# A change to a kernel

A Trainium2 kernel in Tile. Each change is traced through the code before it is run; then its result is given, and at the end why.

## The inputs

From the reference program:

~~~python
D_MODEL = 2048
BATCH = 1
SEQ = 512
DEPTH = 2
MIX_WIDTH = 2048
CONV_WIDTH = 1024
CONV_KERNEL = 31
MOBA_HEADS = 8
MOBA_HEAD_DIM = 128
MOBA_WIDTH = MOBA_HEADS * MOBA_HEAD_DIM
MOBA_BLOCK = 256
MOBA_TOPK = 3
MOBA_QCHUNK = 32
EVEN_IN = 3 * CONV_WIDTH + 4 * MOBA_WIDTH
DSA_HEADS = 16
DSA_HEAD_DIM = 128
DSA_WIDTH = DSA_HEADS * DSA_HEAD_DIM
Q_LORA = 512
KV_LORA = 256
IDX_HEADS = 16
IDX_DIM = 64
DSA_TOPK_MAX = 256
DSA_QCHUNK = 128
ODD_IN = Q_LORA + KV_LORA + IDX_DIM + IDX_HEADS + DSA_WIDTH
N_EVEN = (DEPTH + 1) // 2
N_ODD = DEPTH // 2
EPS = 1e-6
kernel_name = 'hybrid_conformer_moba_dsa_block'
_drawn_inputs = setup_inputs
def setup_inputs(seed: int = 0) -> dict:
    key = jax.random.key(seed)
    ks = jax.random.split(key, 24)
    f32 = jnp.float32
    out_mult = (2.0 * DEPTH) ** -0.5
    def w(k, shape, fan_in, mult=1.0):
        return jax.random.normal(k, shape, f32) * (mult * fan_in ** -0.5)
    def gain(k, shape):
        return 1.0 + 0.02 * jax.random.normal(k, shape, f32)
    def bias(k, shape):
        return 0.02 * jax.random.normal(k, shape, f32)
    return {
        'x': jax.random.normal(ks[0], (BATCH, SEQ, D_MODEL), f32),
        'even_norm': gain(ks[1], (N_EVEN, D_MODEL)),
        'even_w_in': w(ks[2], (N_EVEN, D_MODEL, EVEN_IN), D_MODEL),
        'even_b_glu': bias(ks[3], (N_EVEN, 2 * CONV_WIDTH)),
        'even_w_dw': w(ks[4], (N_EVEN, CONV_KERNEL, CONV_WIDTH), CONV_KERNEL),
        'even_b_dw': bias(ks[5], (N_EVEN, CONV_WIDTH)),
        'even_conv_ln_g': gain(ks[6], (N_EVEN, CONV_WIDTH)),
        'even_conv_ln_b': bias(ks[7], (N_EVEN, CONV_WIDTH)),
        'even_w_pw': w(ks[8], (N_EVEN, CONV_WIDTH, CONV_WIDTH), CONV_WIDTH),
        'even_b_pw': bias(ks[9], (N_EVEN, CONV_WIDTH)),
        'even_w_out': w(ks[10], (N_EVEN, MIX_WIDTH, D_MODEL), MIX_WIDTH, out_mult),
        'odd_norm': gain(ks[11], (N_ODD, D_MODEL)),
        'odd_w_in': w(ks[12], (N_ODD, D_MODEL, ODD_IN), D_MODEL),
        'odd_q_norm': gain(ks[13], (N_ODD, Q_LORA)),
        'odd_w_qb': w(ks[14], (N_ODD, Q_LORA, DSA_WIDTH), Q_LORA),
        'odd_kv_norm': gain(ks[15], (N_ODD, KV_LORA)),
        'odd_w_uk': w(ks[16], (N_ODD, DSA_HEADS, DSA_HEAD_DIM, KV_LORA), DSA_HEAD_DIM),
        'odd_w_uv': w(ks[17], (N_ODD, DSA_HEADS, KV_LORA, DSA_HEAD_DIM), KV_LORA),
        'odd_w_iq': w(ks[18], (N_ODD, Q_LORA, IDX_HEADS * IDX_DIM), Q_LORA),
        'odd_ik_ln_g': gain(ks[19], (N_ODD, IDX_DIM)),
        'odd_ik_ln_b': bias(ks[20], (N_ODD, IDX_DIM)),
        'odd_w_out': w(ks[21], (N_ODD, DSA_WIDTH, D_MODEL), DSA_WIDTH, out_mult),
        'final_norm': gain(ks[22], (D_MODEL,)),
    }
def setup_inputs(seed=0):
    import zlib
    import numpy as np
    out = dict(_drawn_inputs(seed))
    spreads = {}
    factors = {'even_norm': 8.0,
     'even_b_glu': 8.0,
     'even_b_dw': 8.0,
     'even_conv_ln_g': 8.0,
     'even_conv_ln_b': 8.0,
     'even_b_pw': 8.0,
     'odd_norm': 6.607,
     'odd_q_norm': 8.0,
     'odd_kv_norm': 8.0,
     'odd_ik_ln_g': 8.0,
     'odd_ik_ln_b': 8.0,
     'final_norm': 2.824}
    for name, (base, spread) in spreads.items():
        noise = np.random.default_rng([zlib.crc32(name.encode()), seed]).standard_normal(out[name].shape)
        drawn = base * np.exp(spread * noise) if base else spread * noise
        out[name] = jnp.asarray(drawn.astype(out[name].dtype))
    for name, factor in factors.items():
        out[name] = (out[name] * factor).astype(out[name].dtype)
    return out
~~~

## The kernel

This version passes the check below.

~~~python
from contextlib import ExitStack
import concourse.bass as bass
import concourse.tile as tile
from concourse import mybir
F32 = mybir.dt.float32
F32R = mybir.dt.float32r
I32 = mybir.dt.int32
AF = mybir.ActivationFunctionType
OP = mybir.AluOpType
PSUM = bass.MemoryType.PSUM
DRAM = bass.MemoryType.DRAM
P = 128
T = 512
NT = T // P
DM = 2048
KC = DM // P
CW = 1024
NCW = CW // P
TAPS = 31
HE = 8
HO = 16
HI = 16
DI = 64
KTOP = 128
TKP = 4.0
GI = 4
PIECE = 512
EPS = 1e-6
SCALE = 128.0 ** -0.5
IWS = 1.0 / 32.0
BIG = 3.0e38
OUT = -3.4e38
CUT = -3.3e38
def f32(ap):
    return ap.bitcast(F32)
class Builder:
    def __init__(self, tc, ctx, d, out):
        self.tc = tc
        self.nc = tc.nc
        self.d = d
        self.out = out
        self.t = 30.0
        p = lambda name, **k: ctx.enter_context(tc.tile_pool(name=name, bufs=1, **k))
        self.sb = p("sb")
        self.ps = p("ps", space=PSUM)
        self.dr = p("dr", space=DRAM)
        self.n = 0
        self.marks = []
    def at(self, t):
        self.tc.cur_priority = int(1000 * max(t, 1.0))
    def name(self, s):
        self.n += 1
        return f"{s}_{self.n}"
    BUFS = dict(A1=16, A2=16, G=8, Y=16, T=8, C=8, tmp=4, p=2, wr=4, wh=3, wl=3, u=4, pt=8, row=2, col=24, m8=6)
    def s(self, tag, shape=(P, T), dt=F32):
        return self.sb.tile(list(shape), dt, tag=tag, name=self.name(tag), bufs=self.BUFS[tag])
    PB = dict(g=2, s=2, x=3, o=1)
    def psum(self, tag):
        return self.ps.tile([P, 512], F32, tag="ps" + tag, name=self.name("ps" + tag), bufs=self.PB[tag])
    def const(self, name, shape, dt=F32):
        return self.sb.tile(list(shape), dt, tag="k_" + name, name=name, bufs=1)
    def mm3(self, ps, lh, ll, rh, rl, start, stop, first=False):
        mm = self.nc.tensor.matmul
        if first:
            mm(ps, lh, rh, start=start, stop=False)
            mm(ps, lh, rl, start=False, stop=False)
            return mm(ps, ll, rh, start=False, stop=stop)
        i = mm(ps, lh, rl, start=start, stop=False)
        mm(ps, ll, rh, start=False, stop=False)
        mm(ps, lh, rh, start=False, stop=stop)
        return i
    def split(self, src, th, tl, scale=None):
        nc = self.nc
        if scale is None:
            i = nc.scalar.activation(th, src, AF.Copy)
            nc.vector.tensor_tensor(tl, src, f32(th), op=OP.subtract)
        else:
            i = nc.scalar.activation(th, src, AF.Copy, scale=scale)
            nc.vector.scalar_tensor_tensor(tl, src, scale, f32(th), op0=OP.mult, op1=OP.subtract)
        return getattr(i, "ins", i)
    LEAD = 8.0
    def weights(self, dram, t, tags=("wr", "wh", "wl"), queue=None):
        n = dram.shape[-1]
        self.at(t - self.LEAD)
        raw = self.s(tags[0], (P, PIECE))
        wh = self.s(tags[1], (P, PIECE), F32R)
        wl = self.s(tags[2], (P, PIECE), F32R)
        (queue or self.nc.sync).dma_start(raw[:, :n], dram)
        self.split(raw[:, :n], wh[:, :n], wl[:, :n])
        return wh, wl
    STEP = 0.65
    def gemm(self, dram, xs, m=P, tag="g", n=T):
        nk = len(xs)
        ps = self.psum(tag)
        t0 = self.t
        per = PIECE // P
        cuts = list(range(0, nk, per)) + [nk]
        for k0, k1 in zip(cuts, cuts[1:]):
            nkk = k1 - k0
            wh, wl = self.weights(dram[:, k0 * m:(k0 + nkk) * m], t0 + self.STEP * k0)
            for k in range(nkk):
                self.at(t0 + self.STEP * (k0 + k))
                xh, xl = xs[k0 + k]
                i = self.mm3(ps[:m, :n], wh[:, k * m:(k + 1) * m], wl[:, k * m:(k + 1) * m], xh, xl,
                         k0 + k == 0, k0 + k == nk - 1)
                if k0 + k == 0:
                    self.marks.append((i.ins.name, t0))
        self.t = t0 + self.STEP * nk
        self.at(self.t)
        return ps
    XSTEP = 2.0
    def gemm_three(self, drams):
        ps = [self.psum(t) for t in "gsx"]
        t0 = self.t
        cuts = (0, 1, 2, 4, 8, 12, 16)
        for k0, k1 in zip(cuts, cuts[1:]):
            w = [self.weights(dram[:, k0 * P:k1 * P], t0 + self.XSTEP * k0 if k0 else 9.5, ("C", "T", "pt"),
                              self.nc.scalar if k0 == 0 and i else None) for i, dram in enumerate(drams)]
            for k in range(k0, k1):
                self.at(t0 + self.XSTEP * k)
                xh, xl = self.xs[k]
                for i, (wh, wl) in enumerate(w):
                    ws = slice((k - k0) * P, (k - k0 + 1) * P)
                    self.mm3(ps[i], wh[:, ws], wl[:, ws], xh, xl, k == 0, k == KC - 1, first=k < 2)
        self.t = t0 + 33
        return ps
    def colsum(self, src, rows=P, m=P, at=lambda o: None, tag="u"):
        sh, sl = self.s(tag, dt=F32R)[:rows], self.s(tag, dt=F32R)[:rows]
        self.split(src[:rows], sh, sl)
        at(2)
        ps = self.psum("o")
        for i, a in enumerate((sl, sh)):
            self.nc.tensor.matmul(ps[:m, :], self.one[:rows, :m], a, start=i == 0, stop=i == 1)
        return ps[:m, :]
    def rms(self, dst, sq, n, rows=P, t=None, gap=1.0):
        nc = self.nc
        at = (lambda o: None) if t is None else (lambda o: self.at(t + gap * o))
        at(0)
        ps = self.colsum(sq, rows, rows, at)
        at(4)
        v, y = self.s("u")[:rows, :T], self.s("u")[:rows, :T]
        dst = dst[:rows]
        nc.vector.tensor_scalar(v, ps, 1.0 / n, EPS, op0=OP.mult, op1=OP.add)
        nc.scalar.activation(y, v, AF.Abs_reciprocal_sqrt)
        nc.vector.tensor_tensor(dst, y, y, op=OP.mult)
        nc.vector.scalar_tensor_tensor(dst, dst, -0.5, v, op0=OP.mult, op1=OP.mult)
        nc.vector.scalar_tensor_tensor(dst, dst, 1.5, y, op0=OP.add, op1=OP.mult)
        return None if t is None else t + 11
    def inv_rms(self, dst, sq, n, rows=P, t=None, cs=range(NT), gap=1.0, col=None):
        nc = self.nc
        at = (lambda o: None) if t is None else (lambda o: self.at(t + gap * o))
        at(0)
        sq = sq if isinstance(sq, list) else [sq]
        m = len(cs)
        ps = self.psum("o")
        for i, c in enumerate(cs):
            for j, a in enumerate(sq):
                nc.tensor.matmul(ps[:, i:i + 1], a[:rows, c * P:(c + 1) * P], self.ones[:rows, 0:1],
                                 start=j == 0, stop=j == len(sq) - 1)
        at(2)
        v, y = [self.s("m8", (P, 8))[:, :m] for _ in range(2)]
        r = self.s("m8", (P, 8))[:, :m] if col is None else col
        nc.vector.tensor_scalar(v, ps[:, :m], 1.0 / n, EPS, op0=OP.mult, op1=OP.add)
        nc.scalar.activation(y, v, AF.Sqrt)
        nc.vector.reciprocal(y, y)
        nc.vector.tensor_tensor(r, y, y, op=OP.mult)
        nc.vector.scalar_tensor_tensor(r, r, -0.5, v, op0=OP.mult, op1=OP.mult)
        nc.vector.scalar_tensor_tensor(r, r, 1.5, y, op0=OP.add, op1=OP.mult)
        dg = self.s("u")
        at(6)
        for i in range(m):
            nc.vector.tensor_scalar(dg[:, i * P:(i + 1) * P], self.ident, r[:, i:i + 1], None, op0=OP.mult)
        at(9)
        ps = self.psum("o")
        nc.tensor.matmul(ps[:, :m * P], self.ones, dg[:, :m * P], start=True, stop=True)
        if dst is None:
            return ps
        nc.scalar.activation(dst, ps, AF.Copy)
        return None if t is None else t + 11
    def attention(self, q, k, v, bias, ts, tt, tv, ptag="p"):
        nc = self.nc
        px = []
        for c in range(NT):
            w = P * (c + 1)
            self.at(ts(c))
            ps = self.psum("s")
            cs = slice(c * P, (c + 1) * P)
            self.mm3(ps[:, :w], q[0][:, cs], q[1][:, cs], k[0][:, :w], k[1][:, :w], True, True)
            p = self.s(ptag)
            mn, sm = self.s("col", (P, 1)), self.s("col", (P, 1))
            nc.vector.tensor_tensor_reduce(out=p[:, :w], in0=ps[:, :w], in1=bias(c), scale=1.0, scalar=-OUT,
                                           op0=OP.add, op1=OP.min, accum_out=mn)
            nc.scalar.activation(p[:, :w], p[:, :w], AF.Exp, bias=mn, scale=-1.0, accum_out=sm)
            nc.vector.reciprocal(sm, sm)
            nc.vector.tensor_scalar(p[:, :w], p[:, :w], sm, None, op0=OP.mult)
            self.at(tt(c))
            if c == 0:
                px = [self.psum("x") for _ in range(3)]
            for j in range(c + 1):
                b, o = BLOCK[j]
                o += (c - j) * P
                nc.tensor.transpose(px[b][:, o:o + P], p[:, j * P:(j + 1) * P], self.ident)
        parts = []
        for b in (0, 1):
            ph, pl = self.s("pt", dt=F32R), self.s("pt", dt=F32R)
            self.split(px[b], ph, pl)
            parts.append((ph, pl))
        hl = self.s("pt", dt=F32R)
        self.split(px[2][:, :256], hl[:, :256], hl[:, 256:])
        parts.append((hl[:, :256], hl[:, 256:]))
        self.at(tv)
        po = self.psum("o")
        for j in range(NT):
            b, o = BLOCK[j]
            vh, vl = v(j)
            n = T - j * P
            self.mm3(po[:, j * P:], vh, vl, parts[b][0][:, o:o + n], parts[b][1][:, o:o + n], j == 0, j == NT - 1)
        return po
    def setup(self):
        nc, d = self.nc, self.d
        self.at(0)
        idle = self.s("u", dt=F32R)
        nc.vector.memset(f32(idle), 0.0)
        warm = self.s("m8", (P, 8))
        nc.scalar.activation(warm, f32(idle[:, :8]), AF.Copy)
        ps = self.psum("o")
        for i in range(7):
            nc.tensor.matmul(ps, idle[:, :P], idle, start=True, stop=True)
        jp = self.s("tmp", (P, P), I32)
        nc.gpsimd.iota(jp, pattern=[[1, P]], base=0, channel_multiplier=-1)
        self.ident = self.const("ident", (P, P))
        nc.vector.tensor_scalar(self.ident, jp, 0.0, None, op0=OP.is_equal)
        self.cmask = self.const("cmask", (P, T))
        nc.vector.memset(self.cmask, 0.0)
        nc.vector.tensor_scalar(self.cmask[:, T - P:], jp, 0.0, BIG, op0=OP.is_gt, op1=OP.mult)
        self.ones = self.const("ones", (P, P))
        nc.vector.memset(self.ones, 1.0)
        self.one = self.const("one", (P, P), F32R)
        nc.scalar.activation(self.one, self.ones, AF.Copy)
        self.zero_pad = None
        self.cst = self.const("cst", (P, d["cst"].shape[-1]))
        self.xg = self.const("xg", (P, KC))
        self.at(0.5)
        nc.scalar.dma_start(self.xg, d["xg"])
        self.at(30)
        nc.sync.dma_start(self.cst, d["cst"])
        self.r = self.const("r", (P, T))
        self.rcol = self.const("rcol", (P, NT))
    def c(self, key, i=0, rows=P):
        o = COLS[key] + i
        return self.cst[:rows, o:o + 1]
    def load_x(self):
        nc, d = self.nc, self.d
        self.xs = []
        raw = []
        acc = self.s("row")
        for k in range(KC):
            self.at(12 + self.XSTEP * k if k else 1)
            x = self.s("Y")
            nc.sync.dma_start(x, d["xT"][:, k, :])
            tag = "A1" if k < 8 else "A2"
            xh, xl = self.s(tag, dt=F32R), self.s(tag, dt=F32R)
            last = self.split(x, xh, xl, self.xg[:, k:k + 1])
            self.xs.append((xh, xl))
            raw.append(x)
        with self.tc.issue_after(last):
            for k in range(KC):
                self.at(40 + 0.6 * k)
                sq = acc if k == 0 else self.s("tmp")
                nc.scalar.activation(sq, raw[k], AF.Square)
                if k:
                    nc.vector.tensor_tensor(acc, acc, sq, op=OP.add)
        self.inv_rms(self.r, acc, DM, t=54, col=self.rcol)
        self.at(self.t)
    def conv_in(self):
        nc, d = self.nc, self.d
        self.cy, self.ag = [], []
        self.t = 20.0
        for n in range(NCW):
            if n == 0:
                pg, pv, pa = self.gemm_three([d["w_in"][m * NCW] for m in (1, 0, 2)])
                self.at(self.t)
            else:
                pg = self.gemm(d["w_in"][NCW + n], self.xs, tag="x" if n == 1 else "g")
            sg = self.s("tmp")
            nc.vector.tensor_tensor(sg, pg, self.r, op=OP.mult)
            nc.scalar.activation(sg, sg, AF.Sigmoid, bias=self.c("b_glu", NCW + n))
            if n:
                pv = self.gemm(d["w_in"][n], self.xs, tag="x" if n == 1 else "g")
            va = self.s("tmp")
            nc.vector.tensor_tensor(va, pv, self.r, op=OP.mult)
            u = self.s("u", (P, TAPS - 1 + T))
            nc.vector.memset(u[:, :TAPS - 1], 0.0)
            nc.vector.scalar_tensor_tensor(u[:, TAPS - 1:], va, self.c("b_glu", n), sg, op0=OP.add, op1=OP.mult)
            if n:
                pa = self.gemm(d["w_in"][2 * NCW + n], self.xs)
            g = self.s("G")
            nc.vector.tensor_tensor(g, pa, self.r, op=OP.mult)
            nc.scalar.activation(g, g, AF.Silu)
            keep = self.dr.tile([P, T], F32, tag=f"ag_{n}", name=f"ag_{n}", bufs=1)
            nc.sync.dma_start(keep, g)
            self.ag.append(keep)
            y = self.s("C")
            for i in range(TAPS):
                self.at(self.t + 10 + 1.6 * i)
                if i == 0:
                    nc.vector.tensor_scalar(y, u[:, :T], self.c("w_dw", n * TAPS), self.c("b_dw", n),
                                            op0=OP.mult, op1=OP.add)
                else:
                    nc.vector.scalar_tensor_tensor(y, u[:, i:i + T], self.c("w_dw", n * TAPS + i), y,
                                                   op0=OP.mult, op1=OP.add)
            self.cy.append(y)
    def conv_norm(self):
        nc = self.nc
        def step():
            nonlocal t
            t += 1.6
            self.at(t)
        t = self.t
        acc = self.s("row")
        for n in range(1, NCW):
            step()
            nc.vector.tensor_tensor(acc, self.cy[0] if n == 1 else acc, self.cy[n], op=OP.add)
        mu = self.s("row")
        t += 2
        self.at(t)
        nc.scalar.activation(mu, self.colsum(acc), AF.Copy, scale=1.0 / CW)
        yield
        t = self.t
        for n in range(NCW):
            step()
            nc.vector.tensor_tensor(self.cy[n], self.cy[n], mu, op=OP.subtract)
        acc = self.s("row")
        for n in range(NCW):
            self.at(t - 8 + n)
            sq = self.s("u") if n else acc
            nc.scalar.activation(sq, self.cy[n], AF.Square)
            if n:
                step()
                nc.vector.tensor_tensor(acc, acc, sq, op=OP.add)
        rs = self.s("row")
        self.rms(rs, acc, CW, t=t)
        yield
        t = self.t
        for n in range(NCW):
            step()
            nc.vector.tensor_tensor(self.cy[n], self.cy[n], rs, op=OP.mult)
        for n in range(NCW):
            self.at(t + 0.1 * n + n // 4 * 8)
            nc.scalar.activation(self.cy[n], self.cy[n], AF.Silu, scale=self.c("ln_g", n), bias=self.c("ln_b", n))
        yield
    def values(self, g, tags=("gg", "xx")):
        out = []
        for b in range(2):
            t0 = self.t
            ps = [self.psum(tag) for tag in tags[b]]
            for k in range(KC):
                wh, wl = self.weights(self.d["w_v"][g, k], t0 + 1.3 * k)
                self.at(t0 + 1.3 * k)
                xh, xl = self.xs[k]
                for i in range(2):
                    cs = slice((2 * b + i) * P, (2 * b + i + 1) * P)
                    self.mm3(ps[i], xh[:, cs], xl[:, cs], wh, wl, k == 0, k == KC - 1)
            self.t = t0 + 1.3 * KC
            self.at(self.t)
            for i in range(2):
                j = 2 * b + i
                vh, vl = self.s("G", dt=F32R), self.s("G", dt=F32R)
                self.split(ps[i], vh, vl, self.rcol[:, j:j + 1])
                out.append((vh, vl))
        return out
    def heads_qk(self, h):
        nc, parts = self.nc, []
        for w in range(2):
            ps = self.gemm(self.d["w_in"][(3 + w) * NCW + h], self.xs)
            z = self.s("tmp")
            if w == 0:
                nc.vector.scalar_tensor_tensor(z, ps, -SCALE, self.r, op0=OP.mult, op1=OP.mult)
            else:
                nc.vector.tensor_tensor(z, ps, self.r, op=OP.mult)
            zh, zl = self.s("T", dt=F32R), self.s("T", dt=F32R)
            self.split(z, zh, zl)
            parts.append((zh, zl))
        return parts
    def even(self):
        nc, d = self.nc, self.d
        self.conv_in()
        self.ys = [None] * KC
        qk = [self.heads_qk(h) for h in range(2)]
        for h in range(HE):
            if h > 1:
                qk.append(self.heads_qk(h))
            if h % 4 == 0:
                v = self.values(h // 4)
            th = self.t - 20.8
            q, k = qk[h]
            hs = slice(h % 4 * P, (h % 4 + 1) * P)
            po = self.attention(q, k, lambda j: (v[j][0][:, hs], v[j][1][:, hs]),
                                lambda c: self.cmask[:, T - P * (c + 1):],
                                lambda c: th + 23 + 1.3 * c, lambda c: th + 32 + 1.3 * c, th + 42)
            ps = self.gemm(d["w_in"][5 * NCW + h], self.xs)
            g = self.s("T")
            nc.vector.tensor_tensor(g, ps, self.r, op=OP.mult)
            nc.scalar.activation(g, g, AF.Silu)
            y = self.s("tmp")
            nc.vector.tensor_tensor(y, po, g, op=OP.mult)
            yh, yl = self.s("Y", dt=F32R), self.s("Y", dt=F32R)
            self.split(y, yh, yl)
            self.ys[NCW + h] = (yh, yl)
            self.t += 5.3
            if h == 1:
                norm = self.conv_norm()
            if 1 <= h <= 3:
                next(norm)
                self.at(self.t)
        self.at(self.t - 13)
        cs = []
        for n in range(NCW):
            ch, cl = self.s("A1" if n < 4 else "A2", dt=F32R), self.s("A1" if n < 4 else "A2", dt=F32R)
            self.split(self.cy[n], ch, cl)
            cs.append((ch, cl))
        for n in range(NCW):
            self.at(self.t - 10)
            y = self.s("u")
            nc.sync.dma_start(y, self.ag[n])
            ps = self.gemm(d["w_pw"][n], cs)
            nc.vector.scalar_tensor_tensor(y, ps, self.c("b_pw", n), y, op0=OP.add, op1=OP.mult)
            yh, yl = self.s("G", dt=F32R), self.s("T", dt=F32R)
            self.split(y, yh, yl)
            self.ys[n] = (yh, yl)
        ys = self.ys[NCW:] + self.ys[:NCW]
        self.x1 = []
        self.xs = []
        acc = self.s("row")
        for n in range(KC):
            self.at(self.t - 10)
            x = self.s("tmp")
            nc.sync.dma_start(x, d["xT"][:, n, :])
            ps = self.gemm(d["w_out"][n], ys)
            nc.vector.tensor_tensor(x, x, ps, op=OP.add)
            tag = "A1" if n < 8 else "A2"
            xh, xl = self.s(tag, dt=F32R), self.s(tag, dt=F32R)
            self.split(x, xh, xl, self.c("odd_norm", n))
            self.xs.append((xh, xl))
            keep = self.dr.tile([P, T], F32, tag=f"x1_{n}", name=f"x1_{n}", bufs=1)
            nc.sync.dma_start(keep, x)
            self.x1.append(keep)
            if n == 0:
                nc.scalar.activation(acc, x, AF.Square)
            else:
                sq = self.s("u")
                nc.scalar.activation(sq, x, AF.Square)
                nc.vector.tensor_tensor(acc, acc, sq, op=OP.add)
        self.rms(self.r, acc, DM)
    def normed(self, zs, n, key, tag):
        nc = self.nc
        acc = self.s("row")
        for i, z in enumerate(zs):
            if i == 0:
                nc.scalar.activation(acc, z, AF.Square)
            else:
                sq = self.s("u")
                nc.scalar.activation(sq, z, AF.Square)
                nc.vector.tensor_tensor(acc, acc, sq, op=OP.add)
        rs = self.s("row")
        self.rms(rs, acc, n)
        parts = []
        for i, z in enumerate(zs):
            nc.vector.scalar_tensor_tensor(z, z, self.c(key, i), rs, op0=OP.mult, op1=OP.mult)
            zh, zl = self.s(tag, dt=F32R), self.s(tag, dt=F32R)
            self.split(z, zh, zl)
            parts.append((zh, zl))
        return parts
    def scaled(self, n, tag):
        ps = self.gemm(self.d["w_in2"][n], self.xs)
        z = self.s(tag)
        self.nc.vector.tensor_tensor(z, ps, self.r, op=OP.mult)
        return z
    def odd(self):
        nc, d = self.nc, self.d
        cq = self.normed([self.scaled(n, "C") for n in range(4)], 512, "q_norm", "G")
        ckv = self.normed([self.scaled(4 + n, "C") for n in range(2)], 256, "kv_norm", "T")
        m = DI + HI
        ps = self.gemm(d["w_ikw"], self.xs, m=m)
        z = self.s("C")
        nc.vector.tensor_tensor(z[:m, :], ps[:m, :], self.r[:m, :], op=OP.mult)
        iw = self.const("iw", (P, NT, HI))
        px = self.psum("x")
        for c in range(NT):
            nc.tensor.transpose(px[:, c * P:c * P + m], z[:m, c * P:(c + 1) * P], self.ident[:m, :m])
            nc.vector.tensor_scalar(iw[:, c, :], px[:, c * P + DI:c * P + m], IWS, None, op0=OP.mult)
        ik = self.s("C")
        mu = self.colsum(z[:DI, :], DI, DI)
        nc.vector.scalar_tensor_tensor(ik[:DI, :], mu, -1.0 / DI, z[:DI, :], op0=OP.mult, op1=OP.add)
        sq = self.s("u")
        nc.scalar.activation(sq[:DI, :], ik[:DI, :], AF.Square)
        rs = self.s("row")
        self.rms(rs, sq, DI, DI)
        nc.vector.scalar_tensor_tensor(ik[:DI, :], ik[:DI, :], self.c("ik_g", 0, DI), rs[:DI, :],
                                       op0=OP.mult, op1=OP.mult)
        nc.vector.tensor_scalar(ik[:DI, :], ik[:DI, :], self.c("ik_b", 0, DI), None, op0=OP.add)
        nc.sync.dma_start(ik[DI:, :], ik[:DI, :])
        lo, hi = slice(0, DI), slice(DI, P)
        ilh, ihl = self.s("T", dt=F32R), self.s("T", dt=F32R)
        nc.scalar.activation(ihl[lo, :], ik[lo, :], AF.Copy)
        nc.scalar.activation(ilh[hi, :], ik[hi, :], AF.Copy)
        nc.vector.tensor_tensor(ilh[lo, :], ik[lo, :], f32(ihl[lo, :]), op=OP.subtract)
        nc.vector.tensor_tensor(ihl[hi, :], ik[hi, :], f32(ilh[hi, :]), op=OP.subtract)
        h0, zh = self.s("T", dt=F32R), self.s("T", dt=F32R)
        nc.vector.memset(f32(h0[hi, :]), 0.0)
        nc.vector.memset(f32(zh[lo, :]), 0.0)
        nc.scalar.activation(h0[lo, :], ik[lo, :], AF.Copy)
        nc.scalar.activation(zh[hi, :], ik[hi, :], AF.Copy)
        gates = []
        def gate():
            n = len(gates)
            ps = self.gemm(d["w_in2"][6 + n], self.xs)
            g = self.s("Y")
            nc.vector.tensor_tensor(g, ps, self.r, op=OP.mult)
            nc.scalar.activation(g, g, AF.Silu)
            gates.append(g)
        for _ in range(3):
            gate()
        sc = {c: self.s("C") for c in range(1, NT)}
        for i in range(HI // 2):
            ps = self.gemm(d["w_iq"][i], [(a[:, KTOP:], b[:, KTOP:]) for a, b in cq], n=T - KTOP)
            for e in range(2):
                h = 2 * i + e
                own, other = (lo, hi) if e == 0 else (hi, lo)
                iq = self.s("C", dt=F32R)
                n = T - KTOP
                nc.scalar.activation(iq[own, :n], ps[own, :n], AF.Copy)
                nc.vector.tensor_tensor(iq[other, :n], ps[own, :n], f32(iq[own, :n]), op=OP.subtract)
                cross, main = (ilh, h0) if e == 0 else (ihl, zh)
                for c in range(1, NT):
                    w = P * (c + 1)
                    cs = slice(c * P - KTOP, (c + 1) * P - KTOP)
                    px = self.psum("s" if (3 * h + c) % 5 < 2 else "x")
                    nc.tensor.matmul(px[:, :w], iq[:, cs], cross[:, :w], start=True, stop=False)
                    nc.tensor.matmul(px[:, :w], iq[:, cs], main[:, :w], start=False, stop=True)
                    rl = self.s("tmp" if (3 * h + c) % 2 else "u")
                    nc.scalar.activation(rl[:, :w], px[:, :w], AF.Relu)
                    if h == 0:
                        nc.vector.tensor_scalar(sc[c][:, :w], rl[:, :w], iw[:, c, h:h + 1], None, op0=OP.mult)
                    else:
                        nc.vector.scalar_tensor_tensor(sc[c][:, :w], rl[:, :w], iw[:, c, h:h + 1], sc[c][:, :w],
                                                       op0=OP.mult, op1=OP.add)
            self.t += 2
            if i < GI:
                gate()
        tk = self.t + 2
        for c in range(1, NT):
            self.at(tk)
            a = sc[c][:, :P * (c + 1)]
            nc.vector.tensor_tensor(a, a, self.cmask[:, T - P * (c + 1):], op=OP.subtract)
        for r in range(KTOP // 8):
            self.at(tk)
            tk += TKP
            m8 = [self.s("m8", (P, 8)) for _ in range(1, NT)]
            for c in range(1, NT):
                nc.vector.max(m8[c - 1], sc[c][:, :P * (c + 1)])
            for c in range(1, NT):
                a = sc[c][:, :P * (c + 1)]
                nc.vector.match_replace(out=a, in_to_replace=m8[c - 1], in_values=a, imm_value=OUT)
        for c in range(1, NT):
            a = sc[c][:, :P * (c + 1)]
            nc.vector.tensor_scalar(a, a, CUT, BIG, op0=OP.is_gt, op1=OP.mult)
        while len(gates) < HO:
            gate()
        def bias(c):
            return self.cmask[:, T - P:] if c == 0 else sc[c][:, :P * (c + 1)]
        self.ys = []
        D = 9.9
        for pair in range(HO // 2):
            t0 = self.t
            wv, wk, wq0, wq1 = [self.weights(d["w_qk"][pair, :, 512 * i:512 * (i + 1)], t0 + (0, 2.6, 3.9, 12.5)[i])
                                for i in range(4)]
            self.at(t0)
            v = []
            for b in range(2):
                ps = self.psum("g")
                for a in range(2):
                    c = 2 * b + a
                    for k in range(2):
                        cs = slice(c * P, (c + 1) * P)
                        ws = slice(256 * k, 256 * (k + 1))
                        self.mm3(ps[:, 256 * a:256 * (a + 1)], ckv[k][0][:, cs], ckv[k][1][:, cs],
                                 wv[0][:, ws], wv[1][:, ws], k == 0, k == 1)
                vh, vl = self.s("A2", dt=F32R), self.s("A2", dt=F32R)
                self.split(ps, vh, vl)
                v.append((vh, vl))
            for e in range(2):
                h = 2 * pair + e
                th = t0 + D * e + (0 if e else 2.6)
                parts = []
                for i, (w, xs, o) in enumerate(((wk, ckv, 256 * e), ((wq0, wq1)[e], cq, 0))):
                    self.at(th + 1.3 * i)
                    ps = self.psum("g")
                    for k in range(len(xs)):
                        ws = slice(o + P * k, o + P * (k + 1))
                        self.mm3(ps, w[0][:, ws], w[1][:, ws], xs[k][0], xs[k][1], k == 0, k == len(xs) - 1)
                    zh, zl = self.s("A2", dt=F32R), self.s("A2", dt=F32R)
                    if i:
                        nc.scalar.activation(zh, ps, AF.Copy, scale=-SCALE)
                        nc.vector.scalar_tensor_tensor(zl, ps, -SCALE, f32(zh), op0=OP.mult, op1=OP.subtract)
                    else:
                        self.split(ps, zh, zl)
                    parts.append((zh, zl))
                k, q = parts
                def vj(j):
                    o = 256 * (j % 2) + P * e
                    return v[j // 2][0][:, o:o + P], v[j // 2][1][:, o:o + P]
                po = self.attention(q, k, vj, bias, lambda c: th + 6.5 + 1.2 * c, lambda c: th + 12 + 1.2 * c, th + 19, "C")
                y = self.s("tmp")
                nc.vector.tensor_tensor(y, po, gates[h], op=OP.mult)
                yh, yl = self.s("Y", dt=F32R), self.s("A1", dt=F32R)
                self.split(y, yh, yl)
                self.ys.append((yh, yl))
            self.t = t0 + 2 * D
    def final(self):
        nc, d = self.nc, self.d
        late = 3
        x2, x1 = [], []
        acc = self.s("row")
        lasts = []
        def take(n, x, ps, hs):
            nc.vector.tensor_tensor(x[:, hs], x[:, hs], ps, op=OP.add)
            sq = self.s("u") if n else acc
            nc.scalar.activation(sq[:, hs], x[:, hs], AF.Square)
            if n == KC - 1:
                lasts.append(sq)
            elif n:
                nc.vector.tensor_tensor(acc[:, hs], acc[:, hs], sq[:, hs], op=OP.add)
            nc.scalar.activation(x2[n][:, hs], x[:, hs], AF.Copy, scale=self.c("final_norm", n))
        for n in range(KC):
            self.at(self.t - 10)
            x = self.s("tmp")
            nc.sync.dma_start(x, self.x1[n])
            x1.append(x)
            x2.append(self.s("G" if n < 8 else "C"))
            if n < KC - late:
                take(n, x, self.gemm(d["w_out2"][n], self.ys), slice(0, T))
        ws = []
        for i in range(late):
            for k0 in range(0, KC, PIECE // P):
                n = KC - late + i
                ws.append(self.weights(d["w_out2"][n, :, k0 * P:k0 * P + PIECE],
                                       self.t + 5.2 * i + 0.325 * k0, ("wr",) + (("A2", "A2") if i < 2 else ("T", "T"))))
        warm = self.s("m8", (P, 8))
        nc.scalar.activation(warm, acc[:, :8], AF.Sqrt)
        H = T // 2
        for half in range(2):
            hs = slice(half * H, (half + 1) * H)
            for i in range(late):
                n = KC - late + i
                ps = self.psum("g")
                for k in range(KC):
                    self.at(self.t + 0.325 * k)
                    wh, wl = ws[i * 4 + k // 4]
                    o = slice(k % 4 * P, (k % 4 + 1) * P)
                    yh, yl = self.ys[k]
                    self.mm3(ps[:, :H], wh[:, o], wl[:, o], yh[:, hs], yl[:, hs], k == 0, k == KC - 1)
                self.t += 5.2
                self.at(self.t)
                take(n, x1[n], ps[:, :H], hs)
            r = self.inv_rms(None, [acc, lasts[half]], DM, t=None if half else self.t + 2, gap=0.5,
                             cs=range(half * NT // 2, (half + 1) * NT // 2))
            for n in range(0, KC, 2):
                o = self.s(("wr", "wh", "wl")[n // 2 % 3], (P, PIECE))
                for i in range(2):
                    nc.vector.tensor_tensor(o[:, i * H:(i + 1) * H], x2[n + i][:, hs], r[:, :H], op=OP.mult)
                nc.sync.dma_start(self.out[:, n:n + 2, hs], o.rearrange("p (n t) -> p n t", t=H))
BLOCK = ((0, 0), (1, 0), (2, 0), (1, 384))
COLS = {}
TCKW = dict(schedule_with_timeline_sim=True)
def _columns():
    o = 0
    for key, n in (("b_glu", 2 * NCW), ("b_dw", NCW), ("w_dw", NCW * TAPS), ("ln_g", NCW),
                   ("ln_b", NCW), ("b_pw", NCW), ("odd_norm", KC), ("q_norm", 4), ("kv_norm", 2),
                   ("final_norm", KC), ("ik_g", 1), ("ik_b", 1)):
        COLS[key] = o
        o += n
    return o
NCOLS = _columns()
def body(tc, d, out):
    with ExitStack() as ctx:
        b = Builder(tc, ctx, d, out)
        b.setup()
        b.load_x()
        b.even()
        b.odd()
        b.final()
    return b
def layout(inputs):
    import numpy as np
    I = {k: np.asarray(v) for k, v in inputs.items()}
    cont = np.ascontiguousarray
    def tiles(w):
        k, n = w.shape
        return cont(w.reshape(k // P, P, n // P, P).transpose(2, 1, 0, 3)).reshape(n // P, P, k)
    a = {}
    a["xT"] = cont(I["x"][0].T.reshape(KC, P, T).transpose(1, 0, 2))
    wi = I["even_w_in"][0]
    a["w_in"] = tiles(np.concatenate([wi[:, :5 * CW], wi[:, 6 * CW:]], axis=1))
    a["w_v"] = cont(wi[:, 5 * CW:6 * CW].reshape(KC, P, 2, PIECE).transpose(2, 0, 1, 3))
    a["w_pw"] = tiles(I["even_w_pw"][0])
    wo = I["even_w_out"][0]
    a["w_out"] = tiles(np.concatenate([wo[CW:], wo[:CW]], axis=0))
    w2 = I["odd_w_in"][0]
    a["w_in2"] = tiles(np.concatenate([w2[:, :768], w2[:, 848:]], axis=1))
    a["w_ikw"] = cont(w2[:, 768:848].reshape(KC, P, 80).transpose(1, 0, 2)).reshape(P, KC * 80)
    a["w_iq"] = tiles(I["odd_w_iq"][0])
    qb = tiles(I["odd_w_qb"][0]).reshape(HO // 2, 2, P, 512).transpose(0, 2, 1, 3).reshape(HO // 2, P, 1024)
    uk = I["odd_w_uk"][0].reshape(HO // 2, 2, P, 2, P).transpose(0, 4, 1, 3, 2).reshape(HO // 2, P, 512)
    uv = I["odd_w_uv"][0].reshape(HO // 2, 2, 2, P, P).transpose(0, 3, 2, 1, 4).reshape(HO // 2, P, 512)
    a["w_qk"] = cont(np.concatenate([uv, uk, qb], axis=2))
    a["w_out2"] = tiles(I["odd_w_out"][0])
    col = lambda v: v.reshape(-1, P).T
    a["xg"] = cont(col(I["even_norm"][0]))
    pad = lambda v: np.concatenate([v, v]).reshape(P, 1)
    a["cst"] = cont(np.concatenate([
        col(I["even_b_glu"][0]), col(I["even_b_dw"][0]),
        I["even_w_dw"][0].reshape(TAPS, NCW, P).transpose(2, 1, 0).reshape(P, NCW * TAPS),
        col(I["even_conv_ln_g"][0]), col(I["even_conv_ln_b"][0]), col(I["even_b_pw"][0]), col(I["odd_norm"][0]),
        col(I["odd_q_norm"][0]), col(I["odd_kv_norm"][0]), col(I["final_norm"]),
        pad(I["odd_ik_ln_g"][0]), pad(I["odd_ik_ln_b"][0])], axis=1))
    return a
def kernel(**inputs):
    import numpy as np
    import concourse.bacc as bacc
    from concourse.bass_utils import run_bass_kernel_spmd
    arrays = {f"in_{k}": v for k, v in layout(inputs).items()}
    nc = bacc.Bacc("TRN2", target_bir_lowering=False, num_devices=1, dynamic_dma_scratch_size=8192)
    d = {k[3:]: nc.dram_tensor(k, v.shape, mybir.dt.from_np(v.dtype), kind="ExternalInput").ap()
         for k, v in arrays.items()}
    out = nc.dram_tensor("outT", (P, KC, T), F32, kind="ExternalOutput").ap()
    with tile.TileContext(nc, **TCKW) as tc:
        body(tc, d, out)
    r = run_bass_kernel_spmd(nc, [arrays], core_ids=[0])
    o = r.results[0]["outT"]
    return np.ascontiguousarray(o.transpose(2, 1, 0)).reshape(1, T, DM)
~~~

## The check

Each version is built for the chip and then run in the instruction-level simulator with its race detector on. The run must end, and the outputs must be finite and agree with the reference within bounds. A version can fail by a data race, a semaphore race, a deadlock, NaN or inf, wrong values, a read of memory that it has not written, or a refusal by the build. The simulator fills memory that was never written with NaN and refuses most reads of bytes that still belong to an earlier tile. Tile gives a tile its slot at its first write; tiles of one tag take their slots in the order in which the code first writes them, while other ready work may be reordered; a deadlock over slots is found when the kernel is built.

## Change 1, to the kernel above

~~~diff
--- before.py
+++ after.py
@@ -28,6 +28,7 @@
 EPS = 1e-6
 SCALE = 128.0 ** -0.5
 IWS = 1.0 / 32.0
+TURNED = range(2, 7)
 BIG = 3.0e38
 OUT = -3.4e38
 CUT = -3.3e38
@@ -51,7 +52,7 @@
     def name(self, s):
         self.n += 1
         return f"{s}_{self.n}"
-    BUFS = dict(A1=16, A2=16, G=8, Y=16, T=8, C=8, tmp=4, p=2, wr=4, wh=3, wl=3, u=4, pt=8, row=2, col=24, m8=6)
+    BUFS = dict(A1=16, A2=16, G=8, Y=16, T=8, C=8, tmp=4, wr=4, wh=3, wl=3, u=4, pt=7, row=2, col=24, m8=6)
     def s(self, tag, shape=(P, T), dt=F32):
         return self.sb.tile(list(shape), dt, tag=tag, name=self.name(tag), bufs=self.BUFS[tag])
     PB = dict(g=2, s=2, x=3, o=1)
@@ -103,6 +104,8 @@
                 xh, xl = xs[k0 + k]
                 i = self.mm3(ps[:m, :n], wh[:, k * m:(k + 1) * m], wl[:, k * m:(k + 1) * m], xh, xl,
                          k0 + k == 0, k0 + k == nk - 1)
+                if k0 + k == 6:
+                    self.mid = i.ins.name
                 if k0 + k == 0:
                     self.marks.append((i.ins.name, t0))
         self.t = t0 + self.STEP * nk
@@ -177,7 +180,7 @@
             return ps
         nc.scalar.activation(dst, ps, AF.Copy)
         return None if t is None else t + 11
-    def attention(self, q, k, v, bias, ts, tt, tv, ptag="p"):
+    def attention(self, q, k, v, bias, ts, tt, tv, ptag="u"):
         nc = self.nc
         px = []
         for c in range(NT):
@@ -216,6 +219,46 @@
             n = T - j * P
             self.mm3(po[:, j * P:], vh, vl, parts[b][0][:, o:o + n], parts[b][1][:, o:o + n], j == 0, j == NT - 1)
         return po
+    def turned(self, q, k, bias, ts):
+        nc = self.nc
+        z, y = self.turn
+        for c in range(NT):
+            w = P * (c + 1)
+            self.at(ts(c))
+            ps = self.psum("s")
+            cs = slice(c * P, (c + 1) * P)
+            self.mm3(ps[:, :w], q[0][:, cs], q[1][:, cs], k[0][:, :w], k[1][:, :w], True, True)
+            p = self.s("u")
+            mn, sm = self.s("col", (P, 1)), self.s("col", (P, 1))
+            nc.vector.tensor_tensor_reduce(out=p[:, :w], in0=ps[:, :w], in1=bias(c), scale=1.0, scalar=-OUT,
+                                           op0=OP.add, op1=OP.min, accum_out=mn)
+            nc.scalar.activation(p[:, :w], p[:, :w], AF.Exp, bias=mn, scale=-1.0, accum_out=sm)
+            nc.vector.reciprocal(sm, sm)
+            nc.vector.tensor_scalar(p[:, :w], p[:, :w], sm, None, op0=OP.mult)
+            nc.vector.transpose(z[:, :, c, :c + 1, :], p[:, :w].rearrange("p (j b x) -> p b j x", b=4, x=32))
+        for a in range(4):
+            for b in range(4):
+                nc.gpsimd.dma_start(y[32 * b:32 * (b + 1), a], z[32 * a:32 * (a + 1), b])
+    def turned_values(self, v, tv, behind):
+        y = self.turn[1]
+        self.at(tv - 2)
+        tiles = [self.s("pt", dt=F32R) for _ in range(5)]
+        parts = [(tiles[0], tiles[1]), (tiles[2], tiles[3]), (tiles[4][:, :256], tiles[4][:, 256:])]
+        for j in range(NT):
+            b, o = BLOCK[j]
+            n = T - j * P
+            src = y[:, :, j:, j, :].rearrange("p a c i -> p c a i")
+            i = self.split(src, *[x[:, o:o + n].rearrange("p (c a i) -> p c a i", a=4, i=32) for x in parts[b]])
+            if j == 0:
+                self.tc.add_manual_dep(i, behind, mybir.DependencyInfo(mybir.DependencyClass.Sync, mybir.DependencyReason.DATA))
+        self.at(tv)
+        po = self.psum("o")
+        for j in range(NT):
+            b, o = BLOCK[j]
+            vh, vl = v(j)
+            self.mm3(po[:, j * P:], vh, vl, parts[b][0][:, o:o + T - j * P], parts[b][1][:, o:o + T - j * P],
+                     j == 0, j == NT - 1)
+        return po
     def setup(self):
         nc, d = self.nc, self.d
         self.at(0)
@@ -245,6 +288,10 @@
         self.at(30)
         nc.sync.dma_start(self.cst, d["cst"])
         self.r = self.const("r", (P, T))
+        self.turn = [self.const("turn%d" % i, (P, 4 * T)).rearrange("p (b c j i) -> p b c j i", b=4, c=4, j=4)
+                     for i in range(2)]
+        self.at(60)
+        nc.vector.memset(self.turn[0], 0.0)
         self.rcol = self.const("rcol", (P, NT))
     def c(self, key, i=0, rows=P):
         o = COLS[key] + i
@@ -382,11 +429,18 @@
             self.split(z, zh, zl)
             parts.append((zh, zl))
         return parts
+    def gate(self, h, po, g):
+        y = self.s("tmp")
+        self.nc.vector.tensor_tensor(y, po, g, op=OP.mult)
+        yh, yl = self.s("Y", dt=F32R), self.s("Y", dt=F32R)
+        self.split(y, yh, yl)
+        self.ys[NCW + h] = (yh, yl)
     def even(self):
         nc, d = self.nc, self.d
         self.conv_in()
         self.ys = [None] * KC
         qk = [self.heads_qk(h) for h in range(2)]
+        late = None
         for h in range(HE):
             if h > 1:
                 qk.append(self.heads_qk(h))
@@ -394,19 +448,27 @@
                 v = self.values(h // 4)
             th = self.t - 20.8
             q, k = qk[h]
-            hs = slice(h % 4 * P, (h % 4 + 1) * P)
-            po = self.attention(q, k, lambda j: (v[j][0][:, hs], v[j][1][:, hs]),
-                                lambda c: self.cmask[:, T - P * (c + 1):],
-                                lambda c: th + 23 + 1.3 * c, lambda c: th + 32 + 1.3 * c, th + 42)
+            bias = lambda c: self.cmask[:, T - P * (c + 1):]
+            heads = lambda v, h: lambda j: [x[:, h % 4 * P:(h % 4 + 1) * P] for x in v[j]]
+            if h in TURNED:
+                self.turned(q, k, bias, lambda c: th + 23 + 1.3 * c)
+            else:
+                po = self.attention(q, k, heads(v, h), bias, lambda c: th + 23 + 1.3 * c,
+                                    lambda c: th + 32 + 1.3 * c, th + 42)
             ps = self.gemm(d["w_in"][5 * NCW + h], self.xs)
             g = self.s("T")
             nc.vector.tensor_tensor(g, ps, self.r, op=OP.mult)
             nc.scalar.activation(g, g, AF.Silu)
-            y = self.s("tmp")
-            nc.vector.tensor_tensor(y, po, g, op=OP.mult)
-            yh, yl = self.s("Y", dt=F32R), self.s("Y", dt=F32R)
-            self.split(y, yh, yl)
-            self.ys[NCW + h] = (yh, yl)
+            if late:
+                t = self.t
+                po0 = self.turned_values(late[0], t - 3, self.mid)
+                self.gate(h - 1, po0, late[1])
+                self.at(t)
+            if h in TURNED:
+                late = heads(v, h), g
+            else:
+                late = None
+                self.gate(h, po, g)
             self.t += 5.3
             if h == 1:
                 norm = self.conv_norm()
@@ -730,7 +792,7 @@
     import concourse.bacc as bacc
     from concourse.bass_utils import run_bass_kernel_spmd
     arrays = {f"in_{k}": v for k, v in layout(inputs).items()}
-    nc = bacc.Bacc("TRN2", target_bir_lowering=False, num_devices=1, dynamic_dma_scratch_size=8192)
+    nc = bacc.Bacc("TRN2", target_bir_lowering=False, num_devices=1, dynamic_dma_scratch_size=1024)
     d = {k[3:]: nc.dram_tensor(k, v.shape, mybir.dt.from_np(v.dtype), kind="ExternalInput").ap()
          for k, v in arrays.items()}
     out = nc.dram_tensor("outT", (P, KC, T), F32, kind="ExternalOutput").ap()
~~~

### Trace

1. Hunks in order.
   - `TURNED = range(2, 7)` covers heads 2 to 6.
   - `BUFS`: `p` is dropped and `pt` goes from 8 to 7. The default `ptag` becomes `"u"`, so softmax tiles use `u` (4 slots).
   - `gemm` records `self.mid`, the first matmul of k = 6.
   - `turned`: scores (PSUM tag `s`), softmax, VectorE transpose into `turn[0]` (z), then 16 GpSimd DMAs into `turn[1]` (y).
   - `turned_values`: five `pt` tiles, splits read from y, a manual dependency, PSUM tag `o`.
   - `setup`: two constants of [128, 2048] fp32, and a memset of z.
   - `gate` method: `tmp`, two `Y` tiles, `ys`.
   - `even`: heads in `TURNED` are finished one iteration late.
   - `dynamic_dma_scratch_size` goes from 8192 to 1024.

2. Does SBUF still fit? Bytes per partition:
   - A1 32768, A2 32768, G 16384, Y 32768, T 16384, C 16384: 147456.
   - tmp 8192, wr 8192, wh 6144, wl 6144: 176128.
   - u is 4 tiles of 542 fp32, 2168 bytes padded to 2176: 184832.
   - pt 14336, row 4096: 203264. col 24 × 32 and m8 6 × 32: 204224.
   - Constants: ident 512, cmask 2048, ones 512, one 512, cst 336 columns or 1344, xg 64, r 2048, rcol 32, iw 256: 211552.
   - turn 2 × 8192: 227936.

   The active size is 229376; less 1024 of scratch that is 228352. The total fits by a few hundred bytes, taking the scratch as bytes per partition and slots padded to 32 bytes.

3. Is the transposed layout right? The Trainium skill's VectorE page says that a DVE transpose works on independent 32×32 blocks. So `z[:, :, c, :c + 1, :]` gets z[32a+x, b, c, j, i] = p[32a+i, 128j+32b+x]. The DMA `y[32 * b:32 * (b + 1), a]` from `z[32 * a:32 * (a + 1), b]` moves it to partition 32b+x, index a. Each side is [32, 4, 4, 32], 2048 contiguous bytes per partition, and partitions come from dim 0. `src` for j = 0 is "p c a i", giving column 128c+32a+i: key on partition, query on column. For j = 3 only c = 3 is read, and `BLOCK[3]` puts 128 columns at 384 of part 1, beside the 384 of j = 1. The widths agree.

4. Does anything read unwritten bytes? Entries with j > c in z are never transposed, but the 16 DMAs carry all of z. `nc.vector.memset(self.turn[0], 0.0)` writes them first, and y is written over all 128 partitions and all four a before a split. Part 2 is written in columns 0 to 255 of each half of `tiles[4]`, exactly what j = 2 reads. This closes on the memset.

5. Which v does a late head use? `heads = lambda v, h: lambda j: ...` binds v and h as arguments, so `late[0]` made at h = 3 keeps the first `values(0)` list after `v` is rebound. The tiles it names therefore stay live until head 3 is finished.

6. Does y hold the late head's probabilities? At h = 2, `turned` fills y with head 2 and `late` is set. At h = 3 the code order is `self.turned(q, k, ...)`, whose DMAs rewrite y with head 3, then the gate gemm, then `self.turned_values(late[0], ...)`. There is one y, a `bufs=1` constant. Tile keeps the traced order of these accesses: the splits for head 2 come after head 3's DMAs. Head 2's output becomes head 3's probabilities times head 2's values. The same holds at h = 4, 5 and 6; at h = 7, `attention` leaves y alone, so head 6 is right. Finite wrong values follow, if the build finishes.

7. Do the slots allow the lateness across `values(1)`? `values` makes for each of four j a `vh, vl` in tag `G`: 8 tiles, and `G=8`. `values(0)` at h = 0 therefore fills every G slot. Heads 0 to 3 read them; head 3 is in `TURNED`, so its reads sit in `turned_values`, called in iteration h = 4.
   Order at h = 4: `heads_qk(4)`, `values(1)`, `turned(4)`, the gate gemm, `turned_values` of head 3. The first `vh` of `values(1)` needs a G slot, and none is free before head 3's `mm3(po...)`. All four j of that loop read the old tiles.

8. Can head 3's matmuls run while `values(1)` waits? They read `parts`, so j = 0 needs the first split. That split has `self.tc.add_manual_dep(i, behind, ...)` with class Sync and `behind = self.mid`. The last gemm before the call is `self.gemm(d["w_in"][5 * NCW + h], self.xs)` at h = 4; nk = 16, so k = 6 occurs there and `mid` is its matmul. In the call the later instruction is `i` and the named one was traced before it, so `i` waits on `mid`; the argument's name says the same.

9. Can that gemm run? It uses PSUM tag `g`, two slots. `values(1)` with `tags=("gg", "xx")` takes both for b = 0 first, in code order. They are released by `self.split(ps[i], vh, vl, ...)`, whose outputs are the G tiles of step 7. The cycle:
   - split of `values(1)`, b = 0, waits for a G slot held by `values(0)`;
   - that slot waits for head 3's value matmuls;
   - those wait for head 3's first split, which waits for `mid`;
   - `mid` waits for its gemm's `g` bank;
   - the `g` bank waits for the split of `values(1)`.

   Would reordering help? Tiles of one tag are first written in code order, so the gate gemm cannot take a `g` slot ahead of `values(1)`. No priority opens the ring.

10. Remaining places. At h = 3 there is no `values` call, so head 2's delay meets no full G ring. `pt` needs 5 of 7, and `attention` takes 6 of 7. Softmax in `u` is one tile per c, consumed by its transposes. VectorE and ScalarE handle SBUF operands here, GpSimd issues only SBUF DMAs, and no PSUM operand reaches it. Descriptor room in 1024 bytes of scratch is not decided by the printed lines.

11. Two faults are found here. The stale-order use of y gives finite wrong values at the run's end. The G, `mid` and `g` cycle holds on every schedule and is met first, when the build allocates slots. The forecast is a deadlock found at build.

Verdict before the run: it deadlocks (chance of passing: 3 in 100).

### Result

The version deadlocked.

~~~text
DeadlockException: Deadlock detected!
Tile A1_1256_5907 (needed by I-5909, InstActivation from kernel.py::76) is waiting for a slot of tag 'A1' of pool 'sb' (bufs=16); all of that tag's slots are held by A1_10_104, A1_11_105, A1_13_110, A1_14_111, A1_16_116, A1_17_117, A1_19_122, A1_20_123, A1_22_128, A1_23_129, A1_25_134, A1_26_135, A1_28_140, A1_29_141, A1_7_98, A1_8_99.
Tile A2_1264_5923 (needed by I-5925, InstActivation from kernel.py::76) is waiting for a slot of tag 'A2' of pool 'sb' (bufs=16); all of that tag's slots are held by A2_31_146, A2_32_147, A2_34_152, A2_35_153, A2_37_158, A2_38_159, A2_40_164, A2_41_165, A2_43_170, A2_44_171, A2_46_176, A2_47_177, A2_49_182, A2_50_183, A2_52_188, A2_53_189.
Tile G_934_4512 (needed by I-4514, InstActivation from kernel.py::79) is waiting for a slot of tag 'G' of pool 'sb' (bufs=8); all of that tag's slots are held by G_558_2917, G_559_2918, G_560_2921, G_561_2922, G_612_3119, G_613_3120, G_614_3123, G_615_3124.
Tile psg_1008_4786 (needed by I-4793, InstMatmult from kernel.py::69) is waiting for a slot of tag 'psg' of pool 'ps' (bufs=2); all of that tag's slots are held by psg_884_4318, psg_885_4319.
Tile wh_1019_4842 (needed by I-4845, InstActivation from kernel.py::76) is waiting for a slot of tag 'wh' of pool 'sb' (bufs=3); all of that tag's slots are held by wh_1010_4788, wh_1013_4806, wh_1016_4824.
Tile wr_1041_4949 (needed by I-4952, InstDMACopy from kernel.py::89) is waiting for a slot of tag 'wr' of pool 'sb' (bufs=4); all of that tag's slots are held by wr_1018_4841, wr_1032_4895, wr_1035_4913, wr_1038_4931.
If the tiles on a line above must be live at the same time, raise bufs= for their tag or give some of them another tag.
  line 799, in kernel: with tile.TileContext(nc, **TCKW) as tc:
~~~

## Trying a fix

Steps 7 to 9 found it. G_934_4512 is the first G tile of `values(1)`, facing eight G tiles of `values(0)`; psg_1008_4786 is the gate gemm's bank, behind psg_884_4318 and psg_885_4319. The late finish must precede `values(1)` and, for step 6, `turned`.

~~~diff
--- before.py
+++ after.py
@@ -445,4 +445,9 @@
             if h > 1:
                 qk.append(self.heads_qk(h))
+            if late:
+                t = self.t
+                po0 = self.turned_values(late[0], t - 3, self.mid)
+                self.gate(h - 1, po0, late[1])
+                self.at(t)
             if h % 4 == 0:
                 v = self.values(h // 4)
@@ -460,9 +465,4 @@
             nc.vector.tensor_tensor(g, ps, self.r, op=OP.mult)
             nc.scalar.activation(g, g, AF.Silu)
-            if late:
-                t = self.t
-                po0 = self.turned_values(late[0], t - 3, self.mid)
-                self.gate(h - 1, po0, late[1])
-                self.at(t)
             if h in TURNED:
                 late = heads(v, h), g
~~~

Head h - 1 now finishes after `heads_qk(h)`, so `mid` names its second gemm, all G readers precede `values(1)`, and y is split before the next DMAs rewrite it. In code order T holds five of 8 slots there and `pt` five of 7, so no slot ring is left. The few hundred spare bytes and the 1024-byte DMA scratch are untouched and remain the main risk of a refusal; a pass is likely. Chance of passing: 80 in 100.

The patched version passed the check.

The passing run shows the slot ring gone and the 1024-byte scratch accepted; the patched version was not run on a chip. The move also ends the reads of y after the next head has overwritten it. Heads 2 to 6 still finish late, but no longer behind the next head's `turned` and gate gemm. "must precede `values(1)`" is too strong for the slots: an edge to an already traced matmul of `heads_qk(4)` would also break that ring. With one y, order around y does need the finish's splits before the DMAs of `turned`.

## Why change 1 failed

Two rules decide the case. A tag's slots free only after the last reads of the tiles that hold them, and tiles of one tag are first written in code order. So, when the tag is full and no other slot of it comes free first, a deferred last read must not wait on work that cannot go on before the tag's next allocation. `G=8` in `BUFS`, `g=2` in `PB`, the deferred finish and `add_manual_dep` set this up; the first-write order is given with the check.

A further rule, behind the fault of step 6, is that Tile keeps the traced order of conflicting accesses to one tile. A read traced after the next head's rewrite of y gets that head's data, with no race to report. This fault was hidden by the deadlock and follows from the code; no run reached it.

Before the change `attention` finished head 3 within iteration 3, before `values(1)`, with no manual edge and no shared y.

On a chip. The build stops while the instructions are being ordered, so no program exists and nothing reaches a chip.

The trace in hindsight. The forecast of a deadlock was right. Steps 7 to 9 decided it, and the G and `psg` lines of the message confirm their two slot waits. Step 8 inferred from order and naming which end of the manual edge waits; the stall fits that reading, though no line prints the edge.

Step 10 is false in "`attention` takes 6 of 7": two pairs plus `hl` make five `pt` tiles. It is also false in "VectorE and ScalarE handle SBUF operands here": in `turned`, `tensor_tensor_reduce` reads `in0=ps[:, :w]` from PSUM, which VectorE may do.

That the tiles of step 2 fit, and that the scratch left open in step 10 is accepted, is settled for the check by the patched version, which keeps the same `BUFS`, `turn` tiles and scratch size.

To carry over. When a head's last reads are deferred past the next allocation of a full tag, follow the deferred instruction's own waits, manual edges included, and see whether any needs a bank or slot held by the work that waits for the new allocation.
